# A change to a kernel

A Trainium2 kernel in Tile. Each change is traced through the code before it is run; then its result is given, and at the end why.

## The inputs

From the reference program:

~~~python
D_MODEL = 1024
BATCH = 1
SEQ = 256
DEPTH = 2
MEM_LEN = 256
EPS = 1e-6
D_FF = 2816
CONV_WIDTH = 3
CONV_CH = D_MODEL // 2
SWA_HEADS = 8
SWA_KV_HEADS = 2
SWA_HEAD_DIM = 64
WINDOW = 128
MOBA_HEADS = 8
MOBA_KV_HEADS = 4
MOBA_HEAD_DIM = D_MODEL // MOBA_HEADS
MOBA_BLOCK = 256
MOBA_TOPK = 3
MOBA_Q_CHUNK = 16
REL_BUCKETS = 32
REL_MAX_DIST = 128
REL_HEADS = SWA_HEADS
XA_HEADS = 4
XA_HEAD_DIM = 128
XA_W = XA_HEADS * XA_HEAD_DIM
N_EVEN = (DEPTH + 1) // 2
N_ODD = DEPTH // 2
SWA_Q_W = SWA_HEADS * SWA_HEAD_DIM
SWA_KV_W = SWA_KV_HEADS * SWA_HEAD_DIM
EVEN_IN = 3 * CONV_CH + SWA_Q_W + 2 * SWA_KV_W
EVEN_MIX = CONV_CH + SWA_Q_W
MOBA_Q_W = MOBA_HEADS * MOBA_HEAD_DIM
MOBA_KV_W = MOBA_KV_HEADS * MOBA_HEAD_DIM
ODD_IN = MOBA_Q_W + 2 * MOBA_KV_W
DEPTH_2 = 1
CHUNK = 64
D_PLE = 256
D_CONV = 512
CONV_WIDTH_2 = 31
N_HEADS_GLA = 4
D_GLA_K = 256
D_GLA_V = 512
HEAD_K = D_GLA_K // N_HEADS_GLA
HEAD_V = D_GLA_V // N_HEADS_GLA
GATE_RANK = 16
GATE_TAU = 16.0
def setup_inputs(seed=0):
    out = dict(first_inputs(seed))
    for name, value in second_inputs(seed + 1).items():
        if name != "x":
            out[name + "_2"] = value
    return out
def setup_inputs(seed=0):
    import zlib
    import numpy as np
    out = dict(_drawn_inputs(seed))
    spreads = {}
    factors = {'ffn1_norm': 3.516,
     'ev_sinks': 4.247,
     'xa_norm': 8.0,
     'mem_norm': 8.0,
     'ffn2_norm': 5.214,
     'conv_b_2': 3.878,
     'conv_ln_g_2': 3.096,
     'conv_ln_b_2': 8.0,
     'gate_b_2': 3.905,
     'gla_norm_2': 3.432,
     'ffn2_norm_2': 3.567,
     'ple_norm_2': 7.155}
    for name, (base, spread) in spreads.items():
        noise = np.random.default_rng([zlib.crc32(name.encode()), seed]).standard_normal(out[name].shape)
        drawn = base * np.exp(spread * noise) if base else spread * noise
        out[name] = __import__('jax').numpy.asarray(drawn.astype(out[name].dtype))
    for name, factor in factors.items():
        out[name] = (out[name] * factor).astype(out[name].dtype)
    return out
~~~

## The kernel

This version passes the check below. Parts that the changes do not touch are left out, as marked.

~~~python
import math
from contextlib import ExitStack, contextmanager, nullcontext
import numpy as np
import concourse.bass as bass
import concourse.tile as tile
from concourse import mybir
from concourse._compat import with_exitstack
F32 = mybir.dt.float32
F32R = mybir.dt.float32r
U32 = mybir.dt.uint32
AF = mybir.ActivationFunctionType
ALU = mybir.AluOpType
AX = mybir.AxisListType
PSUM = bass.MemoryType.PSUM
DRAM = bass.MemoryType.DRAM
P = 128
T = 256
D = 1024
ND = D // P
DFF = 2816
NFF = DFF // P
UW = 1024
N_UNITS = 517
LAG = 3
HOLD, HOLD2, ASET = 0b11000, 0b100000, 0b10000
XS, XT = 8, (6, 5, 5, 4)
RATE, R_QK, R_V, R_R, R_O, NA = 5, 5, 9, 10, 5, 12
# ... lines 28 to 34 stand in the diff
_PC = {}
_n = 0
for _name, _w in (
    ("ffn1_norm0", 8), ("ffn1_norm1", 8), ("mix_norm0", 8), ("mix_norm1", 8),
    ("xa_norm0", 8), ("xa_norm1", 8), ("ffn2_norm0", 8), ("ffn2_norm1", 8),
    ("mem_norm", 8), ("final_norm", 8), ("ffn1_norm_2", 8), ("mix_norm_2", 8),
    ("ffn2_norm_2", 8), ("ple_norm_2", 8),
    ("ev_conv_w", 12), ("conv_w_2", 124), ("conv_b_2", 4), ("conv_ln_g_2", 4),
    ("conv_ln_b_2", 4), ("gate_b_2", 2), ("gla_norm_2", 4),
):
    _PC[_name] = _n
    _n += _w
N_PC = _n
class Norm:
    def __init__(self, b, h2, finish):
        self.b, self.h2, self.finish = b, h2, finish
        self.f32 = None
        self.sq = [None, None]
        self.state = 0
        self.gap = 12
# ... lines 55 to 57 left out
    def close(self, wait=0, gap=None):
        gap = self.gap if gap is None else gap
        if self.state == 0:
            self.state = 1
            def sums():
                self._rt, spread = self.finish(self)
                self.state = 2
                def end():
                    self._rb = spread()
                    self.state = 3
                    for f in self.waiting:
                        f()
                self.b.after(gap, end)
            self.b.after(wait, sums)
    def then(self, f):
        self.close()
        if self.state == 3:
            f()
        else:
            self.waiting.append(f)
    @property
    def rt(self):
# ... lines 80 to 89 left out
class Builder:
    def __init__(self, ctx, tc, wflat):
        self.ctx, self.tc, self.nc = ctx, tc, tc.nc
        self.wflat = wflat
        self.specs = []
        self.bg = []
# ... lines 96 to 98 left out
        self.spread = self.square = None
        self.n_acts = 0
        e = ctx.enter_context
        self.cpool = e(tc.tile_pool(name="cpool", bufs=1))
        self.stage = e(tc.tile_pool(name="stage", bufs=5))
        self.wpool = e(tc.tile_pool(name="wpool", bufs=7))
        self.work = e(tc.tile_pool(name="work", bufs=2))
        self.small = e(tc.tile_pool(name="small", bufs=4))
        self.psw = e(tc.tile_pool(name="psw", bufs=4, space=PSUM))
        self.psa = e(tc.tile_pool(name="psa", bufs=4, space=PSUM))
        self.dram = e(tc.tile_pool(name="dram", bufs=1, space=DRAM))
    def staged(self, spec):
        u = len(self.specs)
        self.specs.append(spec)
        st = self.stage.tile([P, UW], F32, tag="st", name="st")
        return st, self.wflat[u * P * UW:(u + 1) * P * UW].rearrange("(p c) -> p c", p=P)
# ... lines 115 to 124 stand in the diff
        if blocks <= 0:
            f()
        else:
            self.chores.append([blocks, f])
    def hurry(self):
        self.chores.pop(0)[1]()
    def unit(self, *slabs, raw=False):
        st, src = self.staged(slabs)
        self.nc.sync.dma_start(st, src)
        if raw:
            self.run_bg(self.raw_rate)
            return None, None, st
        w = self.wtile()
        self.halves(st, w, slice(0, UW))
        self.run_bg()
        return w
# ... lines 141 to 162 stand in the diff
    def colspec(self, name, l, cols):
        return tuple((name, l, slice(k * P, (k + 1) * P), cols) for k in range(ND))
    def colunit(self, name, l, cols, raw=False):
        return self.unit(*self.colspec(name, l, cols), raw=raw)
    def rowunit(self, name, l, rows):
        return self.unit((name, l, rows, slice(0, D)))
    def blocks(self, order):
# ... lines 170 to 173 left out
    def vunit(self, name, l, u, c0, raw=False):
        return self.unit(raw=raw, *[(name, l, slice(k * P, (k + 1) * P), slice(c0, c0 + 512)) for k in (2 * u, 2 * u + 1)])
    def mm3(self, ps, w, b, a, first, last):
        hi, lo, raw = w
        s = slice(b * P, (b + 1) * P)
# ... lines 179 to 187 left out
    def mmw(self, bank, w, b, a, first, last):
        hi, lo, _ = w
# ... lines 190 to 200 left out
    def proj(self, units, h, kouter=False, pool=None):
        pool = pool or self.psw
        banks = []
        for i in range(0, len(units), 2):
            banks.append(pool.tile([P, 2, T], F32, tag="bank", name="bank"))
# ... lines 206 to 208 left out
        for c, k in order:
            self.mm3(banks[c // 2][:, c % 2, :], units[c], k, h(k),
                     first=(k == 0 and c % 2 == 0), last=(k == ND - 1))
        return banks
    def projw(self, units, h, kouter=False):
# ... lines 214 to 218 left out
        for c, k in order:
            if k == 0:
                banks[c] = self.psw.tile([P, 2, T], F32, tag="bank", name="bank")
            self.mmw(banks[c], units[c], k, h(k), first=(k == 0), last=(k == ND - 1))
            if k == ND - 1:
                if c % 2 == 0:
                    sums.append(self.work.tile([P, 2, T], F32, tag="sum", name="sum", bufs=4))
                dst = sums[-1][:, c % 2, :]
# ... lines 227 to 229 left out
    def vproj(self, name, l, c0, h, raw=False):
        banks = [self.psw.tile([P, 512], F32, tag="bank", name="bank") for _ in range(2)]
        mm = self.nc.tensor.matmul
        for u in range(ND // 2):
            hi, lo, w = self.vunit(name, l, u, c0, raw)
# ... lines 235 to 237 left out
            for kk, t in order:
# ... lines 239 to 242 left out
                first, last = k == 0, k == ND - 1
# ... lines 244 to 252 left out
    def values(self, v, banks, rt):
        self.nc.vector.tensor_scalar_mul(v[:, 0, :], banks[0], rt[:, 0:1])
        self.nc.scalar.mul(v[:, 1, :], banks[1], rt[:, 1:2])
    @contextmanager
    def acts(self, n):
        self.n_acts += 1
        with self.tc.tile_pool(name=f"act{self.n_acts}", bufs=n) as self.act:
            yield
    def split(self, src, name="a"):
        nc = self.nc
        a = self.act.tile([P, 2, T], F32R, tag="a2", name="a2")
        nc.scalar.copy(a[:, 0, :], src)
        nc.vector.tensor_tensor(a[:, 1, :], src, a[:, 0, :].bitcast(F32), op=ALU.subtract)
        return a, None
    def accumulate(self, parts, finish, tail=2):
        banks = [self.psa.tile([P, 2, T], F32, tag="abank", name="abank") for _ in range(4)]
        n = len(parts)
        for i in range(n - tail):
            w, a = parts[i]()
            for d in range(ND):
                self.mm3(banks[d // 2][:, d % 2, :], w, d, a, first=(i == 0 and d % 2 == 0), last=False)
        rest = [parts[i]() for i in range(n - tail, n)]
        for p in range(4):
            for i, (w, a) in enumerate(rest):
                for d in (2 * p, 2 * p + 1):
# ... lines 278 to 284 stand in the diff
        blocks = self.blocks(order)
        banks = None
        for i in range(n):
            a = operand(i)
            if banks is None:
                banks = [self.psa.tile([P, 2, T], F32, tag="abank", name="abank") for _ in range(4)]
            for d in range(4):
                self.mmw(banks[d], *next(blocks), a, first=(i == 0), last=(i == n - 1))
                if i == n - 1:
                    finish(d, banks[d])
        blocks = self.blocks([(name, l, r, cols[d]) for d in range(4, ND) for r in rows])
        for d in range(4, ND):
# ... lines 297 to 343 stand in the diff
        for c, lst in enumerate(srcs):
            for i, s in enumerate(lst):
                self.nc.tensor.matmul(ps[:, c:c + 1], s, self.ones[:, 0:1], start=(c == 0 and i == 0),
                                      stop=(i == len(lst) - 1), skip_group_check=True)
        return ps[:, 0:ncol]
    def rsqrt(self, ss, n, scale, extra=None):
        nc = self.nc
        v = self.small.tile([P, 8], F32, tag="v", name="v")[:, 0:n]
        r = self.small.tile([P, 8], F32, tag="r", name="r")[:, 0:n]
        if extra is None:
            nc.vector.tensor_scalar(v, ss, scale, EPS, op0=ALU.mult, op1=ALU.add)
        else:
            nc.vector.scalar_tensor_tensor(v, ss, scale, extra, op0=ALU.mult, op1=ALU.mult)
            nc.vector.tensor_scalar_add(v, v, EPS)
        self.mark = nc.gpsimd.tensor_tensor(r, v, self.mhalf[:, 0:n], op=ALU.pow)
        return r
# ... lines 360 to 369 left out
    def bcast(self, dg):
        ps = self.psw.tile([P, 512], F32, tag="bank", name="bank")
        for i, d in enumerate(dg):
            self.nc.tensor.matmul(ps[:, i * P:(i + 1) * P], self.ones, d, start=True, stop=True)
        return ps[:, 0:len(dg) * P]
    def bcast_sb(self, dg, pool=None, tag="rb"):
        ps = self.bcast(dg)
        rb = (pool or self.work).tile([P, T], F32, tag=tag, name=tag)
        self.nc.vector.tensor_copy(rb, ps)
        return rb
    def norm_end(self, n):
        rt = self.rsqrt(self.sumsq(n), 2, 1.0 / D)
        dg = self.diags(rt, 2)
        return rt, lambda: self.bcast_sb(dg)
    def rb2(self, n, w=2):
        return n.rb.unsqueeze(1).to_broadcast([P, w, T])
# ... lines 386 to 392 stand in the diff
        pending = []
        def act(j, gu):
            nc.vector.tensor_tensor(gu, gu, self.rb2(n), op=ALU.mult)
            sg = self.work.tile([P, T], F32, tag="sg", name="sg")
            nc.scalar.activation(sg, gu[:, 0, :], AF.Silu)
            a = self.work.tile([P, T], F32, tag="a", name="a")
            nc.vector.tensor_tensor(a, sg, gu[:, 1, :], op=ALU.mult)
            acts[j] = self.split(a)
        def produce():
            j = nxt[0]
            nxt[0] = j + 1
            specs = [self.colspec(m, l, slice(c + j * P, c + (j + 1) * P)) for m, l, c in (gate, up)]
            us = first(specs) if first and j == 0 else [self.unit(*sp) for sp in specs]
            s = self.projw(us, n, kouter=(j == 0))[0]
            n.then(lambda: pending.append((j, s)))
            for _ in range(min(2, len(pending))):
                act(*pending.pop(0))
        def operand(j):
            while nxt[0] < min(j + 1 + LAG, NFF):
                produce()
            while acts[j] is None:
# ... lines 414 to 420 stand in the diff
        h0 = heads[0]
        blocks = ((0, slice(0, P), slice(P - 1, None, -1)), (1, slice(P, 384), slice(None, None, -1)))
        mx = self.small.tile([P, 4, 2], F32, tag="mx", name="mx")
        den = self.small.tile([P, 4, 2], F32, tag="den", name="den")
        for i, h in enumerate(heads):
            ps = self.psa.tile([P, 512], F32, tag="abank", name="abank")
            score(h, ps)
            for b, sl, bl in blocks:
                nc.vector.tensor_tensor(s[:, i, sl], ps[:, sl], tb[:, i, bl], op=ALU.add)
        for b, sl, bl in blocks:
            nc.vector.tensor_reduce(mx[:, :, b:b + 1], s[:, :, sl], axis=AX.X, op=ALU.max)
        nm = self.small.tile([P, 4, 2], F32, tag="nm", name="nm")
        if sink is not None:
            sk = sink[:, h0:h0 + nh].unsqueeze(2).to_broadcast([P, nh, 2])
            nc.vector.tensor_tensor(mx, mx, sk, op=ALU.max)
            es = self.small.tile([P, 4, 2], F32, tag="es", name="es")
            nc.vector.tensor_tensor(es, sk, mx, op=ALU.subtract)
            nc.scalar.activation(es, es, AF.Exp)
        nc.vector.tensor_scalar_mul(nm, mx, -1.0)
        for i in range(nh):
            for b, sl, bl in blocks:
                nc.scalar.activation(s[:, i, sl], s[:, i, sl], AF.Exp, bias=nm[:, i, b:b + 1],
                                     accum_out=den[:, i, b:b + 1])
        if sink is not None:
            nc.vector.tensor_tensor(den, den, es, op=ALU.add)
        nc.vector.reciprocal(out=den, in_=den)
        for i in range(nh):
            for b, sl, bl in blocks:
                nc.vector.tensor_scalar_mul(s[:, i, sl], s[:, i, sl], den[:, i, b:b + 1])
# ... lines 450 to 454 left out
            ps = self.psw.tile([P, 512], F32, tag="bank", name="bank")
# ... lines 456 to 460 left out
    def bias_tile(self, pool, which, g):
        tb = pool.tile([P, 4, T], F32, tag="tb", name="tb")
        f = self.fdram[which]
        src = bass.AP(tensor=f.tensor, offset=f.offset + 4 * g * 384, ap=[[1, P], [384, 4], [1, T]])
        self.nc.gpsimd.dma_start(tb, src)
        return tb
def _permuted_heads(base):
    idx = []
    for t in range(4):
        idx.append(np.concatenate([np.arange(64) + base + t * 64, np.arange(64) + base + (4 + t) * 64]))
    return idx
@with_exitstack
def two_block_kernel(ctx: ExitStack, tc: tile.TileContext, x_in, mem_in, p_in, params, sinks, table, onehot,
                     gate_up, last_gain, consts, wflat, out):
    nc = tc.nc
    b = Builder(ctx, tc, wflat)
# ... lines 477 to 492 stand in the diff
    def mid(name, l):
        return gain(f"{name}{l}")
    def updater(n, g):
        def f(p, bank):
            xs = x[:, 2 * p:2 * p + 2, :]
            nc.vector.tensor_tensor(xs, bank, xs, op=ALU.add)
            b.norm_pair(n, p, x, g)
        return f
    def updaterw(n, g, scale=1.0):
        def f(d, bank):
            for e in range(2):
                nc.vector.scalar_tensor_tensor(x[:, d, :], bank[:, e, :], scale, x[:, d, :], op0=ALU.mult, op1=ALU.add)
            b.norm_tile(n, d, x, g)
            if d >= 6:
                b.sq_tile(n, d, x)
            elif d % 2:
                b.sq_pair(n, d // 2, x, 0)
        return f
    def double_end(n):
# ... lines 512 to 514 left out
        def squares():
            for p in range(4):
                b.sq_pair(n, p, x, 1, gain("final_norm"))
        def second():
# ... lines 519 to 521 left out
            rt = b.small.tile([P, 2], F32, tag="r12", name="r12")
# ... lines 523 to 526 left out
        def spread():
            rb = b.bcast_sb(dg)
            rb1 = b.bcast_sb(dg1, cp, "rb1")
            g = gain("final_norm")
            b.bg += [lambda: None] * 8
            b.bg += [lambda d=d: nc.vector.scalar_tensor_tensor(x[:, d, :], x[:, d, :], g[:, d:d + 1], rb1,
                                                                op0=ALU.mult, op1=ALU.mult) for d in range(ND)]
            return rb
        return None, spread
    sk = cp.tile([P, 8], F32, tag="sk", name="sk")
    b.fdram = []
    n = b.norm_begin()
    with tc.tile_pool(name="mpool", bufs=1) as mp:
        def mem_end(n):
            rt = cp.tile([P, 2], F32, tag="mrt", name="mrt")
            nc.vector.tensor_copy(rt, b.rsqrt(b.sumsq(n), 2, 1.0 / D))
            dg = b.diags(rt, 2)
# ... lines 544 to 561 stand in the diff
                fs = kvp.tile([8, 384], F32, tag="fs", name="fs")
                nc.vector.tensor_copy(fs, ps[0:8, 0:384])
# ... lines 564 to 572 stand in the diff
        def xattn(l, n, n2):
            with b.acts(4), tc.tile_pool(name=f"xp{l}", bufs=1) as xp:
                k = xp.tile([P, 4, T], F32, tag="k", name="k")
                us = [b.colunit("xa_w_kv", l, slice(c * P, (c + 1) * P)) for c in range(4)]
                for i in range(2):
                    bank = b.projw(us[2 * i:2 * i + 2], memn)[0]
                    nc.vector.tensor_tensor(k[:, 2 * i:2 * i + 2, :], bank, b.rb2(memn), op=ALU.mult)
                    n.close()
                q = xp.tile([P, 4, T], F32, tag="q", name="q")
                us = [b.colunit("xa_w_q", l, slice(c * P, (c + 1) * P)) for c in range(4)]
                for i, bank in enumerate(b.projw(us, n)):
                    nc.vector.scalar_tensor_tensor(q[:, 2 * i:2 * i + 2, :], bank, P ** -0.5, b.rb2(n),
                                                   op0=ALU.mult, op1=ALU.mult)
# ... lines 586 to 588 left out
                def scores(h):
                    ps = b.psa.tile([P, 2, T], F32, tag="abank", name="abank")
# ... lines 591 to 594 left out
                    for t in range(2):
                        nc.scalar.activation(e[:, t, :], ps[:, t, :], AF.Exp, bias=nm[:, h, t:t + 1],
                                             accum_out=den[:, h, t:t + 1])
# ... lines 598 to 603 left out
                def turn(h):
                    ps = b.psa.tile([P, 2, T], F32, tag="abank", name="abank")
# ... lines 606 to 608 left out
                    pts.append(xp.tile([P, 2, T], F32, tag=f"pt{h}", name="pt"))
# ... lines 610 to 615 left out
                for hs in ((0, 1), (2, 3)):
                    po = [b.psw.tile([P, 2, T], F32, tag="bank", name="bank") for _ in hs]
# ... lines 618 to 625 left out
        def even(n, n2):
            with b.acts(8), tc.tile_pool(name="ev", bufs=1) as ep:
                tb = b.bias_tile(ep, 0, 0)
# ... lines 629 to 639 left out
                ps = b.psw.tile([P, 512], F32, tag="bank", name="bank")
# ... lines 641 to 645 left out
                def score(h, ps):
# ... lines 647 to 649 left out
                ys = []
                def conv_tile(i):
# ... lines 652 to 665 left out
                    nc.vector.tensor_tensor(y, bt, y, op=ALU.mult)
                    ys.append(b.split(y))
                po = {}
                def pv(g, s):
                    r = slice(64 * g, 64 * g + 64)
                    for m in range(2):
                        if m not in po:
                            po[m] = b.psw.tile([P, 2, T], F32, tag="bank", name="bank")
                        h = 4 * g + 2 * m
                        pt0, pt1 = b.transpose_probs(ep, s[:, 2 * m:2 * m + 2, :])
                        nc.tensor.matmul(po[m][r, :, :], v[:, 0, r], pt0, start=True, stop=False,
                                         skip_group_check=True)
                        nc.tensor.matmul(po[m][r, :, P:T], v[:, 1, r], pt1, start=False, stop=True,
                                         skip_group_check=True)
                conv_tile(0)
                s = [probs(), probs()]
# ... lines 682 to 697 stand in the diff
                k = op.tile([P, 4, T], F32, tag="k", name="k")
                q = op.tile([P, 8, T], F32, tag="q", name="q")
                v = op.tile([P, 2, 512], F32, tag="v", name="v")
                s = [op.tile([P, 4, 384], F32, tag=f"s{i}", name="s") for i in range(2)]
                for i in range(2):
                    us = [b.colunit("od_w_in", 0, slice(D + c * P, D + (c + 1) * P)) for c in (2 * i, 2 * i + 1)]
                    bank = b.projw(us, n, kouter=(i == 0))[0]
                    n.then(lambda i=i, bank=bank: nc.vector.tensor_tensor(k[:, 2 * i:2 * i + 2, :], bank, b.rb2(n),
                                                                          op=ALU.mult))
                def qproj(i):
                    us = [b.colunit("od_w_in", 0, slice(c * P, (c + 1) * P)) for c in (2 * i, 2 * i + 1)]
                    bank = b.projw(us, n)[0]
                    nc.vector.scalar_tensor_tensor(q[:, 2 * i:2 * i + 2, :], bank, P ** -0.5, b.rb2(n),
                                                   op0=ALU.mult, op1=ALU.mult)
                def score(h, ps):
# ... lines 713 to 717 left out
                tb = b.bias_tile(op, 1, 1)
# ... lines 719 to 727 left out
                ys = []
                for gs in ((0, 1), (2, 3)):
                    po = [b.psw.tile([P, 2, T], F32, tag="bank", name="bank") for _ in gs]
# ... lines 731 to 736 left out
                    for g, bank in zip(gs, po):
                        nc.tensor.matmul(bank[:, :, P:T], v[:, 1, g * P:(g + 1) * P], turned[g][1], start=False,
                                         stop=True, skip_group_check=True)
                    for bank in po:
                        for e in range(2):
                            ys.append(b.split(bank[:, e, :]))
                b.accumulatew("od_w_out", 0, [slice(i * P, (i + 1) * P) for i in range(8)], lambda i: ys[i],
                              updaterw(n2, mid("xa_norm", 1)))
        for l in range(2):
            n2 = b.norm_begin()
            with tc.tile_pool(name=f"early{l}", bufs=1) as kvp:
# ... lines 748 to 755 stand in the diff
                      updaterw(n2, mid("mix_norm", l), 0.5), first)
            n, n2 = n2, b.norm_begin()
            (even if l == 0 else odd)(n, n2)
            n, n2 = n2, b.norm_begin()
            xattn(l, n, n2)
            n, n2 = n2, b.norm_begin()
            if l == 0:
# ... lines 763 to 769 stand in the diff
                  updaterw(n2, fin, 0.5))
            n = n2
    def token_end(n):
        return b.rsqrt(b.sumsq(n), 2, 1.0 / D), lambda: None
    n2 = b.norm_begin()
    b.ffn(n, ("ffn1_w_in_2", 0, 0), ("ffn1_w_in_2", 0, DFF), ("ffn1_w_out_2", 0),
          updaterw(n2, gain("mix_norm_2"), 0.5))
# ... lines 777 to 792 stand in the diff
            ah, al = h[0][:, 0, s], h[0][:, 1, s]
            mm(bank, ah, w[0][:, c], start=first, stop=False)
            mm(bank, ah, w[1][:, c], start=False, stop=False)
            mm(bank, al, w[0][:, c], start=False, stop=last)
            b.tick(2)
        pe = [[b.psa.tile([P, 512], F32, tag="abank", name="abank") for _ in range(2)] for _ in range(2)]
        for i in range(2):
            for t in range(2):
                for k in range(2):
                    products(pe[t][i], t, pk[k], pu[k], slice(i * 512, (i + 1) * 512), k == 0, k == 1)
                n.close(wait=PW)
        xt = pp.tile([P, 2, D], F32, tag="xt", name="xt")
        for i in range(2):
            for t in range(2):
                ps = b.psw.tile([P, 4, P], F32, tag="bank", name="bank")
                for c in range(4):
                    nc.tensor.transpose(ps[:, c, :], x[:, 4 * i + c, t * P:(t + 1) * P], b.ident)
                b.tick()
# ... lines 811 to 816 stand in the diff
            w = c.stop - c.start
            gt = pp.tile([P, 512], F32, tag="gt", name="gt", bufs=3)[:, 0:w]
            nc.scalar.activation(gt, bank, AF.Sigmoid, scale=n.rt[:, t:t + 1])
            if behind:
                behind()
            nc.vector.tensor_tensor(gt, gt, pe[t][c.start // 512][:, c.start % 512:c.start % 512 + w], op=ALU.mult)
# ... lines 823 to 833 stand in the diff
            else:
                nc.vector.tensor_scalar_mul(y[:, t, half[0]], y[:, t, half[0]], rt)
            nc.scalar.dma_start(out[t * P:(t + 1) * P, half[0]], y[:, t, half[0]])
            nc.vector.scalar_tensor_tensor(y[:, t, half[1]], xt[:, t, half[1]], rt, gf[:, half[1]],
                                           op0=ALU.mult, op1=ALU.mult)
            nc.sync.dma_start(out[t * P:(t + 1) * P, half[1]], y[:, t, half[1]])
        for t, bank in enumerate(b.vproj("ple_w_gate_2", 0, 0, n)):
            embed(t, slice(0, 512), bank)()
            nc.vector.tensor_tensor(y[:, t, 0:512], xt[:, t, 0:512], gf[:, 0:512], op=ALU.mult)
        us = [b.vunit("ple_w_gate_2", 0, u, 512) for u in range(ND // 2)]
        squares = None
        for t, c0, c1 in ((0, 0, 512), (1, 0, CUT), (1, CUT, 512)):
            bank = b.psw.tile([P, 512], F32, tag="bank", name="bank")[:, 0:c1 - c0]
            for k in range(ND):
                c = (k % 2) * 512
                products(bank, t, n(k), us[k // 2], slice(c + c0, c + c1), k == 0, k == ND - 1)
            squares = embed(t, slice(512 + c0, 512 + c1), bank, squares)
            if t == 0:
                squares()
                squares = None
# ... lines 854 to 859 left out
def _gla_mixer(b, n, n2, gain, x, gate_up, cst, updater):
    nc, tc = b.nc, b.tc
    NT = 31
    with b.acts(8), tc.tile_pool(name="gla", bufs=1) as gp:
# ... lines 864 to 881 left out
            t = b.work.tile([P, 2, T], F32, tag="sum", bufs=4, name="gu")
# ... lines 883 to 909 left out
        bank = b.psw.tile([P, 2, T], F32, tag="bank", name="bank")
# ... lines 911 to 917 left out
        def decay():
            zb = b.psw.tile([P, 2, T], F32, tag="bank", name="bank")
# ... lines 920 to 939 left out
            eend.append(gp.tile([P, 2, T], F32, tag="t2", name="eend"))
            nc.scalar.activation(eend[0].rearrange(fl), dl.rearrange("p c t -> p (c t)"), AF.Exp, scale=1.0 / 16)
        b.after(GATE_AT, decay)
        q = b.work.tile([P, 2, T], F32, tag="sum", bufs=4, name="q")
        k = b.work.tile([P, 2, T], F32, tag="sum", bufs=4, name="k")
        bank = b.proj([cu(1024 + e * P, RAW_QK) for e in range(2)], n)[0]
        nc.vector.scalar_tensor_tensor(q, bank, 0.125, b.rb2(n), op0=ALU.mult, op1=ALU.mult)
        bank = b.proj([cu(1280 + e * P, RAW_QK) for e in range(2)], n)[0]
        nc.vector.tensor_tensor(k, bank, b.rb2(n), op=ALU.mult)
# ... lines 949 to 955 left out
        for t, bank in enumerate(b.vproj("w_in_2", 0, 1536, n, RAW_V)):
            nc.scalar.mul(v[:, t, :], bank, n.rt[:, t:t + 1])
        sr = []
        def output_gate(i):
            bank = b.proj([cu(2048 + (2 * i + e) * P, RAW_R) for e in range(2)], n)[0]
            rr = b.work.tile([P, 2, T], F32, tag="sum", bufs=4, name="gu")
            nc.vector.tensor_tensor(rr, bank, b.rb2(n), op=ALU.mult)
            sr.append(gp.tile([P, 2, T], F32, tag=("kd", "ke")[i], name="sr"))
# ... lines 964 to 966 left out
            ps = b.psa.tile([P, 2, 2, P], F32, tag="abank", name="abank")
# ... lines 968 to 977 left out
        ps = b.psw.tile([P, 2, 2, P], F32, tag="bank", name="bank")
# ... lines 979 to 982 left out
        st = gp.tile([P, 3, 2, P], F32, tag="state", name="state")
        for c in range(3):
            r = slice(64 * (c % 2), 64 * (c % 2) + 64)
            ps = b.psw.tile([P, 2, P], F32, tag="bank", name="bank")
# ... lines 987 to 998 left out
        def conv_norm():
            lg, lb = gain("conv_ln_g_2", 4), gain("conv_ln_b_2", 4)
            sq = [gp.tile([P, 2, T], F32, tag=tag, name="sq") for tag in ("qd", "eneg")]
            sq = [a[:, e, :] for a in sq for e in range(2)]
            def centre():
                total = b.psw.tile([P, 512], F32, tag="bank", name="bank")[:, 0:T]
# ... lines 1005 to 1015 left out
            def scale(dg):
# ... lines 1017 to 1022 left out
        ys = [None] * 8
# ... lines 1024 to 1029 left out
            ps = b.psa.tile([P, T], F32, tag="abank", name="abank")
# ... lines 1031 to 1040 left out
        def o_norm():
            sums = b.colsum([[osq[h][:, t * P:(t + 1) * P]] for h in range(4) for t in range(2)], 8)
            rt = b.rsqrt(sums, 8, 1.0 / P)
# ... lines 1044 to 1058 left out
        def part(j, i):
            def f():
                b.rate = R_O
                w = b.rowunit("w_out_2", 0, slice(i * P, (i + 1) * P))
                if j == CONV_AT:
                    b.run_bg(len(b.bg))
                    conv_norm()
                while ys[i] is None:
                    b.hurry()
                return w, ys[i]
# ... lines 1069 to 1072 left out
def _constants():
# ... lines 1074 to 1076 left out
    up = same & (i[None, :] < i[:, None])
    consts = np.concatenate([np.eye(P), low, up], axis=1).astype(np.float32)
# ... lines 1079 to 1084 left out
    onehot = np.zeros((33, 2, 384), np.float32)
    for w, ok in enumerate(((dist >= 0) & (dist < 128), dist >= 0)):
        row = np.where(ok, bucket, 32)
        onehot[row, w, u] = 1.0
# ... lines 1089 to 1093 left out
        for name, l, rows, cols in slabs:
# ... lines 1095 to 1104 left out
def kernel(**inputs):
# ... lines 1106 to 1112 left out
    params = np.zeros((P, N_PC), np.float32)
# ... lines 1114 to 1123 left out
    consts, onehot = _constants()
    table = np.full((33, 8), NEG, np.float32)
# ... lines 1126 to 1139 left out
    args = [nc.dram_tensor(k, a.shape, mybir.dt.from_np(a.dtype), kind="ExternalInput").ap()
            for k, a in arrays.items()]
    args.append(nc.dram_tensor("wflat", (N_UNITS * P * UW,), F32, kind="ExternalInput").ap())
    args.append(nc.dram_tensor("out_0_dram", (T, D), F32, kind="ExternalOutput").ap())
    with tile.TileContext(nc) as tc:
        specs = two_block_kernel(tc, *args)
# ... lines 1146 to 1148 left out
~~~

## The check

Each version is built for the chip and then run in the instruction-level simulator with its race detector on. The run must end, and the outputs must be finite and agree with the reference within bounds. A version can fail by a data race, a semaphore race, a deadlock, NaN or inf, wrong values, a read of memory that it has not written, or a refusal by the build. The simulator fills memory that was never written with NaN and refuses most reads of bytes that still belong to an earlier tile. Tile gives a tile its slot at its first write; tiles of one tag take their slots in the order in which the code first writes them, while other ready work may be reordered; a deadlock over slots is found when the kernel is built.

## Change 1, to the kernel above

~~~diff
--- before.py
+++ after.py
@@ -28,7 +28,8 @@
 RAW_QK, RAW_V, RAW_R = False, True, True
 CONV_AT, CONV_WAIT, CONV_SQ, CONV_RMS = 1, 0, 6, 6
 GATE_AT, O_SUM, O_SPREAD = 12, 4, 6
-DE1, DE2, DE3, PW = 3, 8, 5, 10
+DE1, DE2, DE3, PW = 3, 8, 5, 22
+WARM, FIRST, LATE = 9, 36, 7
 CUT = 256
 EPS = 1e-6
 NEG = -1e30
@@ -115,10 +116,11 @@
     def halves(self, st, w, s):
         self.since += 1
         with self.tc.issue_after(self.square.ins) if self.square and ASET >> self.since & 1 else nullcontext():
-            self.nc.scalar.copy(w[0][:, s], st[:, s])
+            hi = self.nc.scalar.copy(w[0][:, s], st[:, s])
         ahead = self.last if HOLD >> self.since & 1 else self.spread if HOLD2 >> self.since & 1 else None
         with self.tc.issue_after(ahead.ins) if ahead else nullcontext():
-            self.nc.vector.tensor_tensor(w[1][:, s], st[:, s], w[0][:, s].bitcast(F32), op=ALU.subtract)
+            lo = self.nc.vector.tensor_tensor(w[1][:, s], st[:, s], w[0][:, s].bitcast(F32), op=ALU.subtract)
+        return hi, lo
     def wtile(self):
         return tuple(self.wpool.tile([P, UW], F32R, tag=t, name=t) for t in ("whi", "wlo")) + (None,)
     def after(self, blocks, f):
@@ -141,22 +143,41 @@
     def first_units(self, specs, x, x_in, n, g):
         st = [self.staged(spec) for spec in specs]
         w = [self.wtile() for _ in specs]
-        half = [slice(0, UW // 2), slice(UW // 2, UW)]
-        dma = self.nc.sync.dma_start
-        for c in range(2):
-            dma(x[:, 4 * c:4 * c + 2, :], x_in[:, 4 * c:4 * c + 2, :])
-            for t, src in st:
-                dma(t[:, half[c]], src[:, half[c]])
-            dma(x[:, 4 * c + 2:4 * c + 4, :], x_in[:, 4 * c + 2:4 * c + 4, :])
-        for c in range(2):
-            self.norm_pair(n, 2 * c, x, g, squares=False)
+        part = [slice(c * UW // 4, (c + 1) * UW // 4) for c in range(4)]
+        sync, act = self.nc.sync, self.nc.scalar
+        behind = {}
+        def then(f, *args):
+            with ExitStack() as stack:
+                for ins in behind.values():
+                    stack.enter_context(self.tc.issue_after(ins))
+                done = f(*args)
+            behind.update((i.ins.engine, i.ins) for i in done)
+        def load_x(p):
+            return [sync.dma_start(x[:, 2 * p:2 * p + 2, :], x_in[:, 2 * p:2 * p + 2, :])]
+        def load_w(queue, u, c):
+            return [queue.dma_start(st[u][0][:, part[c]], st[u][1][:, part[c]])]
+        def silu_table():
+            t = self.small.tile([P, 8], F32, tag="v", name="table")
+            return [act.activation(t[:, 0:1], self.ones[:, 0:1], AF.Silu)]
+        for c in range(4):
+            then(load_x, c)
+            then(load_w, act, 0, c)
+            then(load_w, sync, 1, c)
+        then(silu_table)
+        for c in range(4):
+            then(self.norm_pair, n, c, x, g, False, ND)
             for u in range(2):
-                self.halves(st[u][0], w[u], half[c])
-            self.norm_pair(n, 2 * c + 1, x, g, squares=False)
-        for p in range(4):
-            self.sq_pair(n, p, x, 0)
-        n.close(wait=24, gap=8)
+                then(self.halves, st[u][0], w[u], part[c])
+        def squares():
+            for p in range(4):
+                self.sq_pair(n, p, x, 0)
+        self.bg[:0] = [squares]
+        n.close(wait=FIRST, gap=8)
         return w
+    def warm_up(self, n):
+        bank = self.psa.tile([P, 512], F32, tag="abank", name="abank")
+        for _ in range(n):
+            self.nc.tensor.matmul(bank[:, 0:P], self.ones, self.ones, start=True, stop=True)
     def run_bg(self, n=None):
         for _ in range(min(n or self.rate, len(self.bg))):
             self.bg.pop(0)()
@@ -278,7 +299,7 @@
                     self.mm3(banks[p][:, d % 2, :], w, d, a,
                              first=(n == tail and i == 0 and d % 2 == 0), last=(i == tail - 1))
             finish(p, banks[p])
-    def accumulatew(self, name, l, rows, operand, finish):
+    def accumulatew(self, name, l, rows, operand, finish, late=None):
         n = len(rows)
         cols = [slice(d * P, (d + 1) * P) for d in range(ND)]
         order = [(name, l, r, cols[d]) for r in rows for d in range(4)]
@@ -297,47 +318,56 @@
             bank = self.psw.tile([P, 2, T], F32, tag="bank", name="bank")
             for i in range(n):
                 self.mmw(bank, *next(blocks), operand(i), first=(i == 0), last=(i == n - 1))
+                if late and d == ND - 1 and i == n - LATE:
+                    late()
             finish(d, bank)
     def norm_begin(self, finish=None):
         h2 = self.hpool.tile([P, ND, 2, T], F32R, tag="h2", name="h2")
         return Norm(self, h2, finish or self.norm_end)
-    def norm_tile(self, n, d, x, g):
+    def norm_tile(self, n, d, x, g, vector=6):
         nc = self.nc
         hh, hl = n.h2[:, d, 0, :], n.h2[:, d, 1, :]
-        if d >= 6:
-            nc.vector.tensor_scalar_mul(hh, x[:, d, :], g[:, d:d + 1])
+        if d >= vector:
+            hi = nc.vector.tensor_scalar_mul(hh, x[:, d, :], g[:, d:d + 1])
         else:
-            nc.scalar.mul(hh, x[:, d, :], g[:, d:d + 1])
+            hi = nc.scalar.mul(hh, x[:, d, :], g[:, d:d + 1])
         self.last = nc.vector.scalar_tensor_tensor(hl, x[:, d, :], g[:, d:d + 1], hh.bitcast(F32),
                                                    op0=ALU.mult, op1=ALU.subtract)
         self.since = 0
-    def norm_pair(self, n, p, x, g, squares=True):
+        return hi, self.last
+    def norm_pair(self, n, p, x, g, squares=True, vector=6):
         for d in (2 * p, 2 * p + 1):
-            self.norm_tile(n, d, x, g)
+            done = self.norm_tile(n, d, x, g, vector)
         if squares:
             self.sq_pair(n, p, x, 0)
+        return done
     def sq_pair(self, n, p, x, which, g2=None):
         nc = self.nc
-        dst = self.work.tile([P, 2, T], F32, tag="sq", name="sq", bufs=3)
+        if p == 0:
+            n.sq[which] = dst = self.work.tile([P, 2, T], F32, tag="sqa", name="sqa")
+        else:
+            dst = self.work.tile([P, 2, T], F32, tag="sq", name="sq")
         if g2 is None:
             self.square = nc.scalar.activation(dst, x[:, 2 * p:2 * p + 2, :], AF.Square)
         else:
             for e in range(2):
                 d = 2 * p + e
                 self.square = nc.scalar.activation(dst[:, e, :], x[:, d, :], AF.Square, scale=g2[:, d:d + 1])
-        add = nc.vector.tensor_tensor if which else nc.gpsimd.tensor_tensor
-        if p == 0:
-            n.sq[which] = self.work.tile([P, T], F32, tag="sqa", name="sqa")
-            add(n.sq[which], dst[:, 0, :], dst[:, 1, :], op=ALU.add)
-        else:
-            for e in range(2):
-                add(n.sq[which], n.sq[which], dst[:, e, :], op=ALU.add)
+        acc = n.sq[which]
+        if p:
+            nc.vector.tensor_tensor(acc, acc, dst, op=ALU.add)
+        if p == 3:
+            nc.vector.tensor_tensor(acc[:, 0, :], acc[:, 0, :], acc[:, 1, :], op=ALU.add)
     def sq_tile(self, n, d, x):
-        dst = self.work.tile([P, 2, T], F32, tag="sq", name="sq", bufs=3)[:, 0, :]
-        self.square = self.nc.scalar.activation(dst, x[:, d, :], AF.Square)
-        self.nc.gpsimd.tensor_tensor(n.sq[0], n.sq[0], dst, op=ALU.add)
+        nc = self.nc
+        acc = n.sq[0]
+        if d == 6:
+            nc.vector.tensor_tensor(acc[:, 0, :], acc[:, 0, :], acc[:, 1, :], op=ALU.add)
+        dst = self.work.tile([P, 2, T], F32, tag="sq", name="sq")[:, 0, :]
+        self.square = nc.scalar.activation(dst, x[:, d, :], AF.Square)
+        nc.vector.tensor_tensor(acc[:, 0, :], acc[:, 0, :], dst, op=ALU.add)
     def sumsq(self, n, which=0):
-        a = n.sq[which]
+        a = n.sq[which][:, 0, :]
         return self.colsum([[a[:, t * P:(t + 1) * P]] for t in range(2)], 2)
     def colsum(self, srcs, ncol):
         ps = self.psw.tile([P, 512], F32, tag="bank", name="bank")
@@ -386,7 +416,7 @@
     def ffn(self, n, *args, **kw):
         with self.acts(NFF):
             self.swiglu(n, *args, **kw)
-    def swiglu(self, n, gate, up, down, finish, first=None):
+    def swiglu(self, n, gate, up, down, finish, first=None, late=None):
         nc = self.nc
         acts = [None] * NFF
         nxt = [0]
@@ -414,7 +444,7 @@
                 n.rb
                 act(*pending.pop(0))
             return acts[j]
-        self.accumulatew(*down, [slice(j * P, (j + 1) * P) for j in range(NFF)], operand, finish)
+        self.accumulatew(*down, [slice(j * P, (j + 1) * P) for j in range(NFF)], operand, finish, late)
     def softmax_block(self, heads, score, tb, s, sink=None):
         nc = self.nc
         nh = len(heads)
@@ -477,16 +507,16 @@
     cp = b.cpool
     b.hpool = ctx.enter_context(tc.tile_pool(name="hpool", bufs=1))
     x = cp.tile([P, ND, T], F32, tag="x", name="x")
+    g0 = cp.tile([P, ND], F32, tag="g0", name="g0")
+    nc.scalar.dma_start(g0, params[:, _PC["ffn1_norm0"]:_PC["ffn1_norm0"] + ND])
     pc = cp.tile([P, N_PC], F32, tag="pc", name="pc")
-    nc.scalar.dma_start(pc, params)
     cst = cp.tile([P, 3 * P], F32, tag="cst", name="cst")
     b.ident = cst[:, 0:P]
     b.ones = cp.tile([P, P], F32, tag="ones", name="ones")
     nc.vector.memset(b.ones, 1.0)
-    b.mhalf = cp.tile([P, 8], F32, tag="mhalf", name="mhalf")
+    b.mhalf = cp.tile([P, 48], F32, tag="mhalf", name="mhalf")
     nc.vector.memset(b.mhalf, -0.5)
-    warm = b.small.tile([P, 8], F32, tag="v", name="warm")
-    nc.scalar.activation(warm[:, 0:1], b.ones[:, 0:1], AF.Silu)
+    b.warm_up(WARM)
     def gain(name, n=8):
         c = _PC[name]
         return pc[:, c:c + n]
@@ -544,18 +574,14 @@
             return rt, lambda: b.bcast_sb(dg, cp, "mrb")
         memn = Norm(b, mp.tile([P, ND, 2, T], F32R, tag="m2", name="m2"), mem_end)
         def early(kvp):
-            tbl = kvp.tile([33, 8], F32, tag="tbl", name="tbl")
+            tbl = kvp.tile([33, P], F32, tag="tbl", name="tbl")[:, 0:8]
             oh = kvp.tile([33, 768], F32, tag="oh", name="oh")
             mem = kvp.tile([P, ND, T], F32, tag="mem", name="mem")
-            def load(dst, src):
-                with tc.issue_after(b.mark.ins):
+            def loads():
+                for dst, src in ((tbl, table), (oh, onehot), (sk, sinks.partition_broadcast(P))):
                     nc.gpsimd.dma_start(dst, src)
-            def loads():
-                load(tbl, table)
-                load(oh, onehot)
-                load(sk, sinks.partition_broadcast(P))
             def load_mem(p):
-                load(mem[:, 2 * p:2 * p + 2, :], mem_in[:, 2 * p:2 * p + 2, :])
+                nc.sync.dma_start(mem[:, 2 * p:2 * p + 2, :], mem_in[:, 2 * p:2 * p + 2, :])
             def by_distance(i):
                 ps = b.psw.tile([P, 512], F32, tag="bank", name="bank")
                 nc.tensor.matmul(ps[0:8, 0:384], tbl, oh[:, i * 384:(i + 1) * 384], start=True, stop=True)
@@ -564,9 +590,13 @@
                 fd = b.dram.tile([8, 384], F32, tag=f"fd{i}", name="fd")
                 nc.gpsimd.dma_start(fd, fs)
                 b.fdram.append(fd)
+            def constants():
+                nc.gpsimd.dma_start(cst, consts)
+                nc.gpsimd.dma_start(pc, params)
             skip = [lambda: None]
-            b.bg += skip * 8 + [loads] + skip * 2
+            b.bg += [constants] + skip + [loads] + skip
             b.bg += [f for p in range(4) for f in [lambda p=p: load_mem(p)] + skip]
+            b.bg += skip * 6
             b.bg += [f for i in range(2) for f in [lambda i=i: by_distance(i)] + skip * 4]
             b.bg += [f for p in range(4) for f in [lambda p=p: b.norm_pair(memn, p, mem, gain("mem_norm"))] + skip]
             b.bg.append(lambda: memn.close(8, 20))
@@ -682,16 +712,19 @@
                 b.softmax_block([0, 1, 2, 3], score, tb, s[0], sk)
                 tb = b.bias_tile(ep, 0, 1)
                 conv_tile(1)
-                b.softmax_block([4, 5, 6, 7], score, tb, s[1], sk)
                 conv_tile(2)
                 pv(0, s[0])
+                b.softmax_block([4, 5, 6, 7], score, tb, s[1], sk)
                 conv_tile(3)
-                pv(1, s[1])
-                for m in range(2):
-                    for e in range(2):
-                        ys.append(b.split(po[m][:, e, :]))
+                def operand(i):
+                    if i == 1 and len(ys) == 4:
+                        pv(1, s[1])
+                        for m in range(2):
+                            for e in range(2):
+                                ys.append(b.split(po[m][:, e, :]))
+                    return ys[i]
                 rows = [slice(i * P, (i + 1) * P) for i in range(4)] + _permuted_heads(512)
-                b.accumulatew("ev_w_out", 0, rows, lambda i: ys[i], updaterw(n2, mid("xa_norm", 0)))
+                b.accumulatew("ev_w_out", 0, rows, operand, updaterw(n2, mid("xa_norm", 0)))
         def odd(n, n2):
             with b.acts(8), tc.tile_pool(name="od", bufs=1) as op:
                 tb = b.bias_tile(op, 1, 0)
@@ -748,8 +781,7 @@
                 first = None
                 if l == 0:
                     def first(specs):
-                        w = b.first_units(specs, x, x_in, n, mid("ffn1_norm", 0))
-                        nc.scalar.dma_start(cst, consts)
+                        w = b.first_units(specs, x, x_in, n, g0)
                         early(kvp)
                         return w
                 b.ffn(n, ("ffn1_w_gate", l, 0), ("ffn1_w_up", l, 0), ("ffn1_w_down", l),
@@ -763,7 +795,8 @@
                 fin = mid("ffn1_norm", 1)
             else:
                 gg = cp.tile([P, 8], F32, tag="gg", name="gg")
-                nc.vector.tensor_tensor(gg, gain("final_norm"), gain("ffn1_norm_2"), op=ALU.mult)
+                with tc.issue_after(b.last.ins):
+                    nc.vector.tensor_tensor(gg, gain("final_norm"), gain("ffn1_norm_2"), op=ALU.mult)
                 fin = gg
                 n2.finish, n2.gap = double_end, DE3
             b.ffn(n, ("ffn2_w_gate", l, 0), ("ffn2_w_up", l, 0), ("ffn2_w_down", l),
@@ -777,16 +810,22 @@
     n, n2 = n2, b.norm_begin()
     _gla_mixer(b, n, n2, gain, x, gate_up, cst, updater)
     n, n2 = n2, b.norm_begin(token_end)
+    pk, pu = [], []
+    def embedding():
+        pin = b.work.tile([P, 2, T], F32, tag="sum", name="pin", bufs=4)
+        nc.gpsimd.dma_start(pin, p_in)
+        for k in range(2):
+            a = b.work.tile([P, 2, T], F32R, tag="sum", name="pk", bufs=4)
+            nc.scalar.copy(a[:, 0, :], pin[:, k, :])
+            nc.vector.tensor_tensor(a[:, 1, :], pin[:, k, :], a[:, 0, :].bitcast(F32), op=ALU.subtract)
+            pk.append((a, None))
+        pu.extend(b.rowunit("ple_w_proj_2", 0, slice(k * P, (k + 1) * P)) for k in range(2))
     b.ffn(n, ("ffn2_w_in_2", 0, 0), ("ffn2_w_in_2", 0, DFF), ("ffn2_w_out_2", 0),
-          updaterw(n2, gain("ple_norm_2"), 0.5))
+          updaterw(n2, gain("ple_norm_2"), 0.5), late=embedding)
     n = n2
-    with b.acts(2), tc.tile_pool(name="ple", bufs=1) as pp:
-        pin = pp.tile([P, 2, T], F32, tag="pin", name="pin")
-        nc.gpsimd.dma_start(pin, p_in)
+    with tc.tile_pool(name="ple", bufs=1) as pp:
         gf = pp.tile([P, D], F32, tag="gf", name="gf")
         nc.gpsimd.dma_start(gf, last_gain.partition_broadcast(P))
-        pk = [b.split(pin[:, k, :]) for k in range(2)]
-        pu = [b.rowunit("ple_w_proj_2", 0, slice(k * P, (k + 1) * P)) for k in range(2)]
         mm = nc.tensor.matmul
         def products(bank, t, h, w, c, first, last):
             s = slice(t * P, (t + 1) * P)
@@ -811,6 +850,7 @@
                 (nc.vector.tensor_copy if t else nc.scalar.copy)(xt[:, t, i * 512:(i + 1) * 512],
                                                                  ps.rearrange("p c q -> p (c q)"))
         ss = pp.tile([P, 2, 4], F32, tag="ss", name="ss")
+        nc.gpsimd.memset(ss, EPS)
         y = pp.tile([P, 2, D], F32, tag="y", name="y")
         pieces = [0, 0]
         def embed(t, c, bank, behind=None):
@@ -823,11 +863,13 @@
             nc.vector.tensor_tensor(xt[:, t, c], xt[:, t, c], gt, op=ALU.add)
             piece = pieces[t]
             pieces[t] += 1
-            return lambda: nc.scalar.activation(gt, xt[:, t, c], AF.Square, accum_out=ss[:, t, piece:piece + 1])
+            return lambda: nc.scalar.activation(gt, xt[:, t, c], AF.Square, scale=D ** -0.5,
+                                                accum_out=ss[:, t, piece:piece + 1])
         def write(t):
             total = b.small.tile([P, 8], F32, tag="v", name="total")[:, 0:1]
-            nc.vector.tensor_reduce(total, ss[:, t, 0:pieces[t]], axis=AX.X, op=ALU.add)
-            rt = b.rsqrt(total, 1, 1.0 / D)
+            nc.vector.tensor_reduce(total, ss[:, t, 0:pieces[t] + 1], axis=AX.X, op=ALU.add)
+            rt = b.small.tile([P, 8], F32, tag="r", name="rt")[:, 0:1]
+            nc.gpsimd.tensor_tensor(rt, total, b.mhalf[:, 0:1], op=ALU.pow)
             half = [slice(0, 512), slice(512, D)]
             if t:
                 nc.scalar.mul(y[:, t, half[0]], y[:, t, half[0]], rt)
~~~

### Trace

1. Hunks in order.
 - Constants: PW becomes 22; WARM, FIRST and LATE are added.
 - `halves` returns its two instructions.
 - `first_units`: quarter loads on two queues, ordering through `then`, a Silu preload (tag "v"), `squares` put at the front of `bg`, close wait 36.
 - `warm_up`: matmuls into one "abank".
 - `accumulatew` and `swiglu` gain `late`.
 - `norm_tile`/`norm_pair` gain `vector` and return values.
 - `sq_pair`, `sq_tile`, `sumsq`: `n.sq` is now [P,2,T], tag "sqa"; "sq" drops to 2 slots; the adds go to VectorE.
 - Head of kernel: `g0` added; `pc` loaded later; `mhalf` widened.
 - `early`: `constants` in `bg`, loads without the mark edge, mem on the sync queue, `tbl` widened.
 - `even`: second softmax after `pv(0)`; `pv(1)` inside `operand(1)`.
 - `gg` placed behind `b.last`.
 - `embedding` runs late, using tag "sum" for pin and pk.
 - `ss` is preset to EPS; `write` takes the power directly.

2. Are `then`'s edges consistent? `behind` maps an engine to the last instruction returned for it, and later blocks add edges only to instructions traced earlier. The sync queue gives x0, st1 quarter 0, x1, and so on; ACT gives st0 quarters 0 to 3, the Silu, then `scalar.mul` and copies. `halves` reads `self.square`, still None, and `self.since`, which `norm_tile` has reset: the two calls see 1 and 2, and `HOLD>>1`, `HOLD>>2`, `HOLD2>>1`, `HOLD2>>2` all end in 0. Every edge points backward in program order, as slot order does, and every tile first written here finds a free slot, so no cycle forms.

3. Do the quarters cover their tiles? `part` is 0:256, 256:512, 512:768, 768:1024 of UW=1024. `load_x(c)` for c=0, 1, 3 covers d=0-1, 2-3, 6-7, with c=2 taking 4-5. `norm_pair(n,c,x,g,False,ND)` binds squares=False, vector=8, so every hi part is on ScalarE. The gain is `g0`, written by its DMA before `first_units` is traced. The Silu reads `ones` after its memset. All of x, h2, st, whi and wlo is written before use.

4. Can `pc` or `cst` be read before `constants` is traced? After `first`, `bg` is [squares, constants, skip, loads, ...]. Each later `unit` call ends in `run_bg`, popping at least one entry. Pair j=0 uses the returned units; j=1 brings two `unit` calls, so squares and constants are out by then even at one entry per call. The norm's sums wait 36 block ticks. The exact tick in `mmw` is left out; at one per block, j=0 and j=1 give 32, so the sums fall in j=2. `hurry` could fire them sooner, but in `operand` it follows four `produce` calls. `diags` presumably reads `ident` there, after the DMA. `gain("mix_norm0")` is read in `finish`, later still; `mem_norm` is read in `bg` after constants. `sk`, `tbl` and `oh` come from `loads`, ahead of both `by_distance` calls. Closed by the list order.

5. Does the longer wait exhaust "sum"? Before `operand(0)` hurries, j=0..3 are produced: four sums, four slots. `act` drains them once the norm ends, so there is no fifth live tile.

6. Square sums. `sq_pair` p=0 writes `n.sq` by ScalarE; p=1, 2, 3 add both columns; p=3 folds column 1 into column 0. In `updaterw`, d=1,3,5 call pairs 0,1,2; d=6 folds and adds x6 squared, d=7 adds x7 squared. Column 0 then holds all eight, and `sumsq` reads column 0. For which=1 the loop p=0..3 ends with the same fold. Its reader (lines 519 to 521) is left out. Live "sqa" tiles: memn's ends in ffn1; `double_end` has two; two slots suffice.

7. `warm_up` writes one psa bank nine times with start=True, from one engine, with operands already written. TensorE completes matmuls in program order by the Trainium skill, and the bank is free for reuse after the ninth. Nobody reads it, and accumulation in a later tile begins with `first`.

8. `even`: `pv(0)` leaves po[0] and po[1] in two of four psw slots. The second softmax's scores use psa. `accumulatew` calls `operand(0)`, then writes four psa banks; `operand(1)` finds len(ys)==4 and runs `pv(1)`, whose transposes use the two free psw slots. ys reaches eight entries, against acts(8). In the second pass len is 8, so nothing repeats. psw tiles for d=4..7 come after the splits of po. Could the moved code clobber s[1]? It is written by softmax 4-7 and, outside that softmax, read only in `pv(1)`.

9. `late`: n=22, LATE=7, so it fires at d=7, i=15. The second block stream holds 88 blocks, 8 per unit; block 81 lies in unit 10, the last (80 to 87), so the two row units follow it. wpool holds 7. "sum" takes pin, pk0 and pk1 of 4, and all gate/up sums were consumed while operands were built. Later code in the printed tail takes no "sum" tile, so nothing waits for the slots that pk holds until `products`. `(a, None)` matches `h[0][:, 0, s]`. pin is DMA-written before both reads. Specs are appended in execution order and the unit count does not change.

10. `ss`: [P,2,4], memset to EPS. Token tile 0 has pieces 0,1; tile 1 has 0,1,2. The reduce spans pieces+1 columns: 3 and 4, the last untouched and holding EPS. Scale D**-0.5 makes each square x²/1024, so the total is mean plus EPS, and the power -0.5 gives rt. Would `accum_out` add onto EPS? The former code used it on an `ss` never initialised, which would not have passed the check if it added, so it replaces. The gpsimd operands are SBUF.

11. Space: "sq" falls by 2 KiB and "sqa" rises by 2 KiB; g0, mhalf and tbl add under 1 KiB. The ffn1 peak from printed tiles is about 201 KiB (stage 20, weights 56, work 22, h2 16, x 8, acts 44, m2 16, early 13, rest about 6) against about 208; hidden tiles such as the diags are not summed. psa at the tail: four pe banks, after ffn2's psa banks are finished.

12. PW=22 only delays `token_end`; `n.rt` is needed in `embed`. vproj's two psw banks plus one for the sums make three of four. `gg` is traced after `b.last`, with its reader later.

13. No fault follows from the printed lines. The riskiest new access is the late load of `pc`/`cst`; the order of `bg`, with constants second and the two `unit` calls of j=1 before the sums, closes it. Remaining doubt is in hidden lines and the space margin. The forecast is a pass.

Verdict before the run: it passes the check (chance of passing: 83 in 100).

### Result

The version passed the check.

## Why change 1 passed

A near version read memory that it had not written, or went out of bounds:

~~~text
RuntimeError: Attempt to read data for sbuf tensor cst_85 (id: 9) accessed memory that's uninitialized
~~~

From that version to this one:

~~~diff
--- before.py
+++ after.py
@@ -172,5 +172,5 @@
             for p in range(4):
                 self.sq_pair(n, p, x, 0)
-        self.bg[:0] = [lambda: None, lambda: None, squares]
+        self.bg[:0] = [squares]
         n.close(wait=FIRST, gap=8)
         return w
@@ -592,8 +592,8 @@
                 b.fdram.append(fd)
             def constants():
-                nc.sync.dma_start(cst, consts)
-                nc.sync.dma_start(pc, params)
+                nc.gpsimd.dma_start(cst, consts)
+                nc.gpsimd.dma_start(pc, params)
             skip = [lambda: None]
-            b.bg += skip + [constants, loads] + skip
+            b.bg += [constants] + skip + [loads] + skip
             b.bg += [f for p in range(4) for f in [lambda p=p: load_mem(p)] + skip]
             b.bg += skip * 6
~~~

The risk is `cst`. The old `nc.scalar.dma_start(cst, consts)` in `first` is gone, so the tile is filled only when `constants` is popped from `bg`. `b.ident` is its first 128 columns, and `norm_end` calls `diags`, likely the reader.

Tile takes dependencies in traced order (code and message): a read traced before the DMA gets no wait and finds unwritten bytes.

Here `bg` begins `[squares, constants, ...]`. The first pair's units come from `first`; each later pair calls `unit` twice, and each `unit` runs `run_bg`. At one entry per call, both are out at j=1. `FIRST` is 36 blocks and a pair has 16, so the sums come in j=2, after 32.

The near version's list began with two empties, `squares`, an empty, then `constants`, fifth. Four `unit` calls precede the sums, so four entries were popped and `constants` was not among them. That agrees with "sbuf tensor cst_85 ... uninitialized". The starting rate and `mmw`'s tick are left out; one entry per unit and one tick per block fit both runs. The message names no reader. The move from the sync to the gpsimd queue need not matter: a traced DMA is waited for on either (not run apart).

On a chip. No chip run of this version is shown, and a pass in the simulator leaves that open.

The trace in hindsight. The forecast was right, and step 4 decided it. It found `constants` second in `bg`, two `unit` calls for j=1, and the sums in j=2 after 32 of 36 ticks. The near version fails by the same count, with four pops and `constants` fifth.



Step 4 rested on left-out lines for `mmw`'s tick, the starting rate and `diags` ("presumably reads `ident`"). Step 6 left the reader of the second square sum open, and step 11 left hidden tiles out of its space sum. The pass settles space and that reader for this build and simulator only.

To carry over. When a constant's load moves from straight-line code into a background list, count the entries popped before its first reader is traced, taking the slowest pop rate the code allows; the DMA must be traced before that reader.
